# Phase 2 tail: closed-form second norm for the second token block, and a new interleaving of its residual adds, transposes, modulates and splits

A Trainium2 kernel in Tile, reviewed for correctness before it was run.

## The reference

~~~python
import jax, jax.numpy as jnp
from jax import lax
import numpy as np
D_MODEL = 2048
BATCH = 1
SEQ = 256
DEPTH = 1
CTX_LEN = 256
GRID_W = 64
HG_HEADS = 8
HG_KEY_DIM = 128
HG_VAL_DIM = 128
HG_KEY_WIDTH = HG_HEADS * HG_KEY_DIM
HG_WIDTH = HG_HEADS * HG_VAL_DIM
CONV_CH = D_MODEL - HG_WIDTH
CONV_GROUPS = 8
CONV_WIDTH = 31
CHUNK = 64
D_FF = 5632
FFN_CONV = 3
N_MOD = 6
EPS = 1e-6
LN_EPS = 1e-5
IN_SIZES = (HG_KEY_WIDTH, HG_KEY_WIDTH, HG_KEY_WIDTH, HG_WIDTH, HG_WIDTH, CONV_CH, CONV_CH)
IN_COLS = sum(IN_SIZES)
kernel_name = "hgrn2_conformer_hybrid_dit"
def rms_norm(x, w):
    xf = x.astype(jnp.float32)
    y = xf * lax.rsqrt(jnp.mean(xf * xf, axis=-1, keepdims=True) + EPS)
    return (y * w.astype(jnp.float32)).astype(x.dtype)
def modulate(h, shift, scale):
    return h * (1 + scale) + shift
def dwconv1d(x, w, b):
    k, ch = w.shape
    pad = k // 2
    y = lax.conv_general_dilated(x, w[:, None, :].astype(x.dtype), window_strides=(1,),
                                 padding=((pad, pad),), dimension_numbers=('NWC', 'WIO', 'NWC'),
                                 feature_group_count=ch)
    return y + b.astype(x.dtype)
def dwconv2d_grid(x, w, b):
    bsz, length, ch = x.shape
    rows = length // GRID_W
    kh, kw = w.shape[0], w.shape[1]
    xg = x.reshape(bsz, rows, GRID_W, ch)
    y = lax.conv_general_dilated(xg, w[:, :, None, :].astype(x.dtype), window_strides=(1, 1),
                                 padding=((kh // 2, kh // 2), (kw // 2, kw // 2)),
                                 dimension_numbers=('NHWC', 'HWIO', 'NHWC'), feature_group_count=ch)
    return y.reshape(bsz, length, ch) + b.astype(x.dtype)
def group_layer_norm(u, w, b):
    bsz, length, ch = u.shape
    ug = u.astype(jnp.float32).reshape(bsz, length, CONV_GROUPS, ch // CONV_GROUPS)
    mu = jnp.mean(ug, axis=-1, keepdims=True)
    d = ug - mu
    var = jnp.mean(d * d, axis=-1, keepdims=True)
    y = (d * lax.rsqrt(var + LN_EPS)).reshape(bsz, length, ch)
    return (y * w.astype(jnp.float32) + b.astype(jnp.float32)).astype(u.dtype)
def hgrn2_chunk_scan(q, logf, k, v, s0):
    bsz, length, nh, dk = q.shape
    dv = v.shape[-1]
    n = length // CHUNK
    mask = jnp.tril(jnp.ones((CHUNK, CHUNK), dtype=bool))[:, :, None]
    def to_chunks(t):
        return t.reshape(bsz, n, CHUNK, nh, t.shape[-1]).transpose(1, 0, 3, 2, 4)
    def step(state, xs):
        qc, lc, kc, vc = xs
        bcum = jnp.cumsum(lc, axis=-2)
        b_last = bcum[:, :, -1:, :]
        o_inter = jnp.einsum('bhck,bhkv->bhcv', qc * jnp.exp(bcum), state)
        diff = bcum[:, :, :, None, :] - bcum[:, :, None, :, :]
        decay = jnp.exp(jnp.where(mask, diff, -jnp.inf))
        att = jnp.einsum('bhtk,bhsk,bhtsk->bhts', qc, kc, decay)
        o = o_inter + jnp.einsum('bhts,bhsv->bhtv', att, vc)
        new_state = jnp.exp(b_last[:, :, 0, :])[..., None] * state + \
            jnp.einsum('bhck,bhcv->bhkv', kc * jnp.exp(b_last - bcum), vc)
        return new_state, o
    s_fin, o = lax.scan(step, s0, (to_chunks(q), to_chunks(logf), to_chunks(k), to_chunks(v)))
    o = o.transpose(1, 0, 3, 2, 4).reshape(bsz, length, nh, dv)
    return o, s_fin
def hgrn2_direction(q, f_raw, v, lb, s0, reverse):
    if reverse:
        q, f_raw, v = jnp.flip(q, 1), jnp.flip(f_raw, 1), jnp.flip(v, 1)
    lb32 = lb.reshape(HG_HEADS, HG_KEY_DIM).astype(jnp.float32)
    f = lb32 + (1.0 - lb32) * jax.nn.sigmoid(f_raw.astype(jnp.float32))
    o, s_fin = hgrn2_chunk_scan(q.astype(jnp.float32), jnp.log(f), 1.0 - f, v.astype(jnp.float32), s0)
    if reverse:
        o = jnp.flip(o, 1)
    return o, s_fin
def hgrn2_readout(o, g, w):
    o = o * lax.rsqrt(jnp.mean(o * o, axis=-1, keepdims=True) + EPS) * w.astype(jnp.float32)
    bsz, length = o.shape[0], o.shape[1]
    return (o.reshape(bsz, length, HG_WIDTH) * jax.nn.silu(g.astype(jnp.float32))).astype(g.dtype)
def conformer_conv(a, b, conv_w, conv_b, ln_w, ln_b):
    u = a * jax.nn.sigmoid(b)
    u = dwconv1d(u, conv_w, conv_b)
    u = group_layer_norm(u, ln_w, ln_b)
    return jax.nn.silu(u)
def split_columns(p):
    points = []
    s = 0
    for n in IN_SIZES[:-1]:
        s += n
        points.append(s)
    return jnp.split(p, points, axis=-1)
def project(h, w_in):
    q, ff, fb, v, g, a, b = split_columns(h @ w_in)
    bsz, length = h.shape[0], h.shape[1]
    hk = lambda t: t.reshape(bsz, length, HG_HEADS, HG_KEY_DIM)
    hv = lambda t: t.reshape(bsz, length, HG_HEADS, HG_VAL_DIM)
    return hk(jax.nn.silu(q)), hk(ff), hk(fb), hv(v), g, a, b
def token_mixers(h, hc, w_in, lb_f, lb_b, hg_norm_w, conv_w, conv_b, conv_ln_w, conv_ln_b, w_out, ctx_out):
    q, ff, fb, v, g, a, b = project(h, w_in)
    qc, ffc, fbc, vc, gc, ac, bc = project(hc, w_in)
    zero = jnp.zeros((h.shape[0], HG_HEADS, HG_KEY_DIM, HG_VAL_DIM), jnp.float32)
    oc_f, sc_f = hgrn2_direction(qc, ffc, vc, lb_f, zero, False)
    oc_b, sc_b = hgrn2_direction(qc, fbc, vc, lb_b, zero, True)
    o_f, _ = hgrn2_direction(q, ff, v, lb_f, sc_f, False)
    o_b, _ = hgrn2_direction(q, fb, v, lb_b, sc_b, True)
    y = jnp.concatenate([hgrn2_readout(o_f + o_b, g, hg_norm_w),
                         conformer_conv(a, b, conv_w, conv_b, conv_ln_w, conv_ln_b)], axis=-1) @ w_out
    if not ctx_out:
        return y, None
    yc = jnp.concatenate([hgrn2_readout(oc_f + oc_b, gc, hg_norm_w),
                          conformer_conv(ac, bc, conv_w, conv_b, conv_ln_w, conv_ln_b)], axis=-1) @ w_out
    return y, yc
def conv_ffn(h, w_up, cw, cb, w_down, grid):
    gate, val = jnp.split(h @ w_up, 2, axis=-1)
    if grid:
        gate = dwconv2d_grid(gate, cw, cb)
    else:
        gate = dwconv1d(gate, cw[FFN_CONV // 2], cb)
    return (jax.nn.gelu(gate, approximate=False) * val) @ w_down
def setup_inputs(seed: int = 0) -> dict:
    key = jax.random.key(seed)
    ks = jax.random.split(key, 20)
    nrm = lambda k, shape, s: jax.random.normal(k, shape, jnp.float32) * s
    D = D_MODEL
    return {
        "x": nrm(ks[0], (BATCH, SEQ, D), 1.0),
        "c": nrm(ks[1], (BATCH, D), 1.0),
        "ctx": nrm(ks[2], (BATCH, CTX_LEN, D), 1.0),
        "c_ctx": nrm(ks[3], (D,), 1.0),
        "w_mod": nrm(ks[4], (DEPTH, D, N_MOD * D), 0.5 * D ** -0.5),
        "b_mod": nrm(ks[5], (DEPTH, N_MOD * D), 0.02),
        "norm_w": 1.0 + nrm(ks[6], (DEPTH, 4, D), 0.02),
        "w_in": nrm(ks[7], (DEPTH, D, IN_COLS), D ** -0.5),
        "lb_logits": nrm(ks[8], (2, DEPTH, HG_KEY_WIDTH), 1.0),
        "hg_norm_w": 1.0 + nrm(ks[9], (DEPTH, HG_VAL_DIM), 0.02),
        "conv_w": nrm(ks[10], (DEPTH, CONV_WIDTH, CONV_CH), CONV_WIDTH ** -0.5),
        "conv_b": nrm(ks[11], (DEPTH, CONV_CH), 0.02),
        "conv_ln_w": 1.0 + nrm(ks[12], (DEPTH, CONV_CH), 0.02),
        "conv_ln_b": nrm(ks[13], (DEPTH, CONV_CH), 0.02),
        "w_out": nrm(ks[14], (DEPTH, D, D), D ** -0.5),
        "ffn_up": nrm(ks[15], (DEPTH, D, 2 * D_FF), D ** -0.5),
        "ffn_conv_w": nrm(ks[16], (DEPTH, FFN_CONV, FFN_CONV, D_FF), (FFN_CONV * FFN_CONV) ** -0.5),
        "ffn_conv_b": nrm(ks[17], (DEPTH, D_FF), 0.02),
        "ffn_down": nrm(ks[18], (DEPTH, D_FF, D), D_FF ** -0.5),
    }
def reference(x, c, ctx, c_ctx, w_mod, b_mod, norm_w, w_in, lb_logits, hg_norm_w, conv_w, conv_b,
              conv_ln_w, conv_ln_b, w_out, ffn_up, ffn_conv_w, ffn_conv_b, ffn_down):
    p = jax.nn.softmax(lb_logits.astype(jnp.float32), axis=1)
    lbs = jnp.cumsum(p, axis=1) - p[:, :1]
    silu_c = jax.nn.silu(c)
    silu_cc = jax.nn.silu(c_ctx)
    xc = ctx
    for l in range(DEPTH):
        ctx_out = l < DEPTH - 1
        mod = (silu_c @ w_mod[l] + b_mod[l])[:, None, :]
        modc = silu_cc @ w_mod[l] + b_mod[l]
        sh1, sc1, g1, sh2, sc2, g2 = jnp.split(mod, N_MOD, axis=-1)
        sh1c, sc1c, g1c, sh2c, sc2c, g2c = jnp.split(modc, N_MOD, axis=-1)
        h = modulate(rms_norm(x, norm_w[l, 0]), sh1, sc1)
        hc = modulate(rms_norm(xc, norm_w[l, 0]), sh1c, sc1c)
        y, yc = token_mixers(h, hc, w_in[l], lbs[0, l], lbs[1, l], hg_norm_w[l], conv_w[l], conv_b[l],
                             conv_ln_w[l], conv_ln_b[l], w_out[l], ctx_out)
        x = x + g1 * rms_norm(y, norm_w[l, 1])
        h2 = modulate(rms_norm(x, norm_w[l, 2]), sh2, sc2)
        x = x + g2 * rms_norm(conv_ffn(h2, ffn_up[l], ffn_conv_w[l], ffn_conv_b[l], ffn_down[l], True),
                              norm_w[l, 3])
        if ctx_out:
            xc = xc + g1c * rms_norm(yc, norm_w[l, 1])
            h2c = modulate(rms_norm(xc, norm_w[l, 2]), sh2c, sc2c)
            xc = xc + g2c * rms_norm(conv_ffn(h2c, ffn_up[l], ffn_conv_w[l], ffn_conv_b[l], ffn_down[l], False),
                                     norm_w[l, 3])
    return x
_drawn_inputs = setup_inputs
def setup_inputs(seed=0):
    import zlib
    import numpy as np
    out = dict(_drawn_inputs(seed))
    spreads = {}
    factors = {'ctx': 8.0,
     'c_ctx': 8.0,
     'norm_w': 4.092,
     'hg_norm_w': 22.574,
     'conv_b': 35.286,
     'conv_ln_w': 64.0,
     'conv_ln_b': 64.0,
     'ffn_conv_b': 8.0}
    for name, (base, spread) in spreads.items():
        noise = np.random.default_rng([zlib.crc32(name.encode()), seed]).standard_normal(out[name].shape)
        drawn = base * np.exp(spread * noise) if base else spread * noise
        out[name] = __import__('jax').numpy.asarray(drawn.astype(out[name].dtype))
    for name, factor in factors.items():
        out[name] = (out[name] * factor).astype(out[name].dtype)
    return out
~~~

## The kernel before

This version passed the check below.

Parts that the change does not touch are left out, as marked.

~~~python
import numpy as np
import concourse.bacc as bacc
import concourse.bass as bass
import concourse.tile as tile
from concourse import mybir
from concourse.bass_utils import run_bass_kernel_spmd
F32 = mybir.dt.float32
F32R = mybir.dt.float32r
U8 = mybir.dt.uint8
ALU = mybir.AluOpType
AF = mybir.ActivationFunctionType
PSUM = bass.MemoryType.PSUM
P = 128
D = 2048
SEQ = 256
DEPTH = 1
HEADS = 8
HW = 1024
CONVW = 31
DFF = 5632
NFF = DFF // P
KB = D // P
EPS = 1e-6
LN_EPS = 1e-5
TAP = 0.65
ET = mybir.EngineType
P0_ROW = 1
P0_PRIO = 300
P0_X, P0_C = 0, 0
P0_E = 1, 1, 2
GEMV_N = 1
GEMV_CAP = 3
ACT_M = 64
GEMV_H = {"ff": 2, "fb": 0, "q": 1, "b": 1, "a": 0}
GEMV_G = 0.2
GEMV_W = 0.7
WARM2 = 22
G_HEADS = 6
H2_J = 2
P0_ENG = {ET.PE, ET.SP}
Y_DG, Y_CR, Y_CX, Y_O, Y_OT, Y_CT = 18, 7, 6, 2.5, 7, 9
Y_GT, Y_NORM = {2: 14, 3: 14, 4: 5, 5: 5}, 4
WBUF = 2048 + 64
WIDE, NARROW = (0, 0), (16, 16)
LEVELS = (1, 2, 4, 8, 16, 32, 64)
_PCOLS = [
    ("cT", KB),
    ("ccT", KB),
    ("lb", 2 * DEPTH * HEADS),
    ("bmod", 6 * KB),
    ("nw", 4 * KB),
    ("cw", HEADS * CONVW),
    ("cb", HEADS),
    ("lnw", HEADS),
    ("lnb", HEADS),
    ("hgw", 1),
    ("fcw", NFF * 9),
    ("fcb", NFF),
]
_POFF = {}
_n = 0
for _name, _w in _PCOLS:
    _POFF[_name] = (_n, _n + _w)
    _n += _w
NPAR = _n
def _ap(t, off, dims):
    return bass.AP(t.tensor, t.offset + off, [list(t.ap[0])] + [list(d) for d in dims])
class _H2:
    def __init__(self, k, wo, x1):
        self.k, self.nc, self.wo, self.x1 = k, k.nc, wo, x1
        self.ps, self.ht = {}, {}
    def transpose(self, tb, q, dg, bank):
        ps = self.ps[tb, q] = bank("x2T")
        for j in range(4):
            kb = q * 4 + j
            self.nc.tensor.matmul(ps[:, j * P:(j + 1) * P], self.x1[:, tb, kb * P:(kb + 1) * P], dg, start=True,
                                  stop=True)
    def modulate(self, tb, q, act, js=range(4)):
        ps = self.ps[tb, q]
        if 0 in js:
            self.ht[tb, q] = self.wo.tile([P, 4, P], F32, tag="ht2", name="ht2", bufs=3)
        ht = self.ht[tb, q]
        for j in js:
# ... lines 84 to 86 left out
            if act:
                self.nc.scalar.activation(ht[:, j, :], pv, AF.Identity, scale=sc, bias=sh)
            else:
                self.nc.vector.tensor_scalar(ht[:, j, :], pv, sc, sh, op0=ALU.mult, op1=ALU.add)
    def part(self, i, tb, q):
        return self.k.h2[:, q * 4:(q + 1) * 4, i, tb * P:(tb + 1) * P]
    def hi(self, tb, q):
        self.nc.scalar.copy(self.part(0, tb, q), self.ht[tb, q])
    def lo(self, tb, q):
        self.nc.vector.tensor_sub(self.part(1, tb, q), self.ht.pop((tb, q)), self.part(0, tb, q).bitcast(F32))
class _Kernel:
    def __init__(self, tc, a):
# ... lines 99 to 104 left out
    def raw_tile(self, src, prio=600):
        with self.tc.high_priority(prio):
            raw = self.stg.tile([P, 2048], F32, tag="raw", name="raw", bufs=3)
            self.nc.sync.dma_start(raw, src)
        return raw
    def wtile(self, i, prio=600, hi=None, lo=None):
        src, (oh, ol) = self.srcs[i], self.places[i]
        raw = self.raws.pop(0) if self.raws else self.raw_tile(src, prio)
        with self.tc.high_priority(prio):
            if hi is None:
                hi = self.stg.tile([P, WBUF], F32R, tag="whi", name="whi", bufs=3)[:, oh:oh + 2048]
            self.nc.scalar.copy(hi, raw)
            if lo is None:
                lo = self.stg.tile([P, WBUF], F32R, tag="wlo", name="wlo", bufs=3)[:, ol:ol + 2048]
            self.nc.vector.tensor_sub(lo, raw, hi.bitcast(F32))
        return hi, lo
    def start_stream(self, srcs, places):
        self.srcs = srcs
# ... lines 123 to 128 left out
    def take(self, ahead=True):
# ... lines 130 to 132 left out
        if ahead:
            self.stage()
        return cur
    def stage(self):
        room = self.room.pop(0) if self.room else (None, None)
        if self.pos < len(self.srcs):
            self.nxt = self.wtile(self.pos, self.prio, *room)
    def spawn(self, kind, gen):
        old = self.tasks.pop(kind, None)
        if old is not None:
            for _ in old[1]:
                pass
        self.tasks[kind] = [next(gen), gen]
    def tick(self, us):
        for kind in list(self.tasks):
            t = self.tasks[kind]
            t[0] -= us
            while t[0] <= 0:
                w = next(t[1], None)
                if w is None:
                    del self.tasks[kind]
                    break
                t[0] += w
    def finish(self, *kinds):
        for kind in kinds:
            if kind in self.tasks:
                for _ in self.tasks.pop(kind)[1]:
                    pass
    def mm3_w(self, out, hi, lo, xh, xl, kb, start, stop):
        nc = self.nc
        wh = hi[:, kb * P:(kb + 1) * P]
        wl = lo[:, kb * P:(kb + 1) * P]
        nc.tensor.matmul(out, wh, xh, start=start, stop=False)
        nc.tensor.matmul(out, wh, xl, start=False, stop=False)
        nc.tensor.matmul(out, wl, xh, start=False, stop=stop)
    def mm3_x(self, out, hi, lo, xh, xl, kb, start, stop, w=512, tick=True):
        nc = self.nc
        wh = hi[:, kb * w:(kb + 1) * w]
        wl = lo[:, kb * w:(kb + 1) * w]
        nc.tensor.matmul(out, xh, wh, start=start, stop=False)
        nc.tensor.matmul(out, xh, wl, start=False, stop=False)
# ... lines 174 to 179 left out
    def mm_tile(self, name="mm"):
        return self.pmm.tile([P, 512], F32, tag="mm", name=name)
    def ax_tile(self, name="ax"):
        return self.pax.tile([P, 512], F32, tag="ax", name=name)
    def par(self, name, i=0, n=1):
        o = _POFF[name][0]
        return self.params[:, o + i:o + i + n]
    def rsqrt(self, out, t):
        self.nc.gpsimd.tensor_tensor(out, t, self.mhalf[:, :out.shape[-1]], op=ALU.pow)
    def order(self, engines=None):
# ... lines 190 to 195 left out
    def run(self):
        tc, nc, a = self.tc, self.nc, self.a
        def enter(**kw):
            p = tc.tile_pool(**kw)
            return p, p.__enter__()
        def leave(p):
            p.__exit__(None, None, None)
# ... lines 203 to 208 left out
        self.gemv_list = [(s, kb) for s in (2, 3, 4) for kb in range(KB)]
        win = lambda i, h: a["win"][i, h]
        srcs = []
        for h in range(HEADS):
# ... lines 213 to 221 left out
        self.x0 = self.gp.tile([P, 4, 512], F32, tag="x0", name="x0")
        self.big0 = self.gp.tile([P, 4, 512], F32, name="big0")
        self.big = self.gp.tile([P, 2, 4, 512], F32, tag="big", name="big")
        flat = lambda i: (self.big[:, i - 1] if i else self.big0).rearrange("p b c -> p (b c)")
        self.oT = flat(1).rearrange("p (h t) -> p h t", h=HEADS)
        self.yc = flat(2).rearrange("p (h t) -> p h t", h=HEADS)
        self.new_gacc = lambda: flat(0)
        hTp, self.hTp = enter(name="hTp", bufs=1, side="right")
        self.hT = self.hTp.tile([P, KB, 2, 512], F32R, name="hT")
# ... lines 231 to 253 left out
        self.y_hi = yt.tile([P, KB, SEQ], F32R, name="y_hi")
        y_lo = yt.tile([P, KB - HEADS, SEQ], F32R, name="y_lo")
        y_lo2 = self.gp.tile([P, HEADS, SEQ], F32R, tag="x0", name="y_lo2")
# ... lines 257 to 266 left out
        self.h2 = h2.tile([P, KB, 2, SEQ], F32R, name="h2")
        wop, wo = enter(name="wo", bufs=1)
        self.phase2(wo)
        leave(wop)
        leave(ytp)
# ... lines 272 to 274 left out
        self.hid_hi = hid.tile([P, NFF, SEQ], F32R, name="hid_hi")
        self.hid_lo = hid.tile([P, NFF, SEQ], F32R, name="hid_lo")
# ... lines 277 to 289 left out
    def consts(self):
        nc, a, cst = self.nc, self.a, self.cst
        self.params = cst.tile([P, NPAR], F32, name="params")
        nc.sync.dma_start(self.params, a["params"])
        self.ident = cst.tile([P, P], F32, name="ident")
        self.masks = cst.tile([P, 5, 32], U8, name="masks")
        self.onecol = cst.tile([P, 1], F32, name="onecol")
        nc.gpsimd.memset(self.onecol, 1.0)
        self.mhalf = cst.tile([P, 2], F32, name="mhalf")
# ... lines 299 to 301 left out
        mx = cst.tile([P, n], F32, name="lbmx")
# ... lines 303 to 305 left out
        ex = cst.tile([P, DEPTH, n], F32, name="lbex")
# ... lines 307 to 309 left out
        sm = cst.tile([P, n], F32, name="lbsm")
# ... lines 311 to 317 left out
        cum = cst.tile([P, n], F32, name="lbcum")
# ... lines 319 to 321 left out
        self.lb = cst.tile([P, n], F32, name="lbv")
        nc.vector.tensor_sub(self.lb, cum, ex[:, 0, :])
        self.oml = cst.tile([P, n], F32, name="oml")
# ... lines 325 to 327 left out
        self.cs = cst.tile([P, 2 * KB], F32, name="cs")
        nc.scalar.activation(self.cs, cc, AF.Sigmoid)
        nc.vector.tensor_mul(self.cs, cc, self.cs)
        self.bsc1 = cst.tile([P, KB], F32, name="bsc1")
        nc.vector.tensor_scalar_add(self.bsc1, self.par("bmod", KB, KB), 1.0)
        self.ab = cst.tile([P, 2, KB, 2], F32, name="ab")
        self.mc = cst.tile([P, 4, KB], F32, name="mc")
    def late_consts(self):
        self.nc.sync.dma_start(self.ident, self.a["ident"])
    def load_masks(self, p0):
        nc, a = self.nc, self.a
        nm = 5 * 32
        mk = p0.tile([P, nm], F32, tag="mk", name="mk")
        nc.sync.dma_start(mk, a["masks"])
        nc.vector.tensor_copy(self.masks.rearrange("p l s -> p (l s)"), mk)
    def phase0(self, p0, px, srcs):
        nc, a = self.nc, self.a
        x0, big = self.x0, self.big
        rstd = p0.tile([P, 4], F32, name="rstd0")
# ... lines 347 to 353 left out
        def square_x(b, i):
            if i == 0:
                sums[b] = self.sm.tile([P, 5], F32, tag="ss5", name="ss5", bufs=4)
            ss = sums[b][:, i:i + 1]
            src = (x0[:, b, :], self.big0[:, b, :], big[:, :, b, :])[i]
            if i == 0 and b:
                junk = p0.tile([P, 512], mybir.dt.bfloat16, tag="mkv", name="junkv")
                nc.vector.scalar_tensor_tensor(junk, src, 1.0 / D, src, op0=ALU.mult, op1=ALU.mult, accum_out=ss)
            else:
                junk = p0.tile([P, 2, 512], mybir.dt.bfloat16, tag="mk", name="junk")
# ... lines 364 to 374 left out
        vw = self.vx.tile([P, 2, 2, 1024], F32R, tag="vx", name="vw")
        rows = {}
        vt = p0.tile([P, 4, 256], F32, name="vt")
        cz = p0.tile([P, KB, 32], F32, name="cz")
# ... lines 379 to 381 left out
        def gemv_row(q, t):
            if t == 0:
                rows[q] = px.tile([P, 512], F32, tag="row", name="row", bufs=P0_ROW)
            tag, n = (("raw", 3), ("whi", 3), ("wlo", 3))[self.nt % 3]
            self.nt += 1
            w = self.stg.tile([P, 2048 if tag == "raw" else WBUF], F32, tag=tag, name="mraw", bufs=n)[:, 0:2048]
# ... lines 388 to 391 left out
            if t == 3:
                r = p0.tile([P, 512], F32, tag="rows", name="rows")
# ... lines 394 to 396 left out
        def columns(q):
# ... lines 398 to 400 left out
            cv = self.sm.tile([P, 2, 2, 2], F32, tag="cv", name="cv", bufs=2)
            nc.vector.reduce_sum(cv, col.rearrange("p (s j g c) -> p s j c g", s=2, j=2, g=4)[:, :, :, 0:2, :],
                                 axis=mybir.AxisListType.X)
            A = self.ab[:, 1, q * 2:(q + 1) * 2, :]
            B = self.ab[:, 0, q * 2:(q + 1) * 2, :]
# ... lines 406 to 419 left out
        def make_h(q):
            for kb in (2 * q, 2 * q + 1):
                tp = tps.pop(kb)
                ht = p0.tile([P, 512], F32, tag="ht", name="ht", bufs=2)
# ... lines 424 to 428 left out
        def v_raw(n, q):
            raw = p0.tile([P, 1024], F32, tag="vraw", name="vraw", bufs=2)
# ... lines 431 to 463 left out
        def first_m(b, tp):
            ht = p0.tile([P, 2, P], F32, tag="ht", name="ht", bufs=2)
# ... lines 466 to 584 left out
        self.v = self.vx.tile([P, 4, HW], F32, tag="vx", name="v")
# ... lines 586 to 596 left out
    def gemv_tile(self, s, kb):
        nc = self.nc
        w = self.stg.tile([P, 2048], F32, tag="raw", name="graw", bufs=3)
# ... lines 600 to 655 left out
    def head_gemm(self, h):
        st = {}
        for key, n in (("ff", 512), ("fb", 512), ("q", SEQ)):
            st[key] = self.gemm_w(key, self.hT, n)
            self.gemv(GEMV_H[key] + (1 if h == 0 else 0))
        self.spawn("head", self.head(h, st))
    def head(self, h, st):
        nc, hp = self.nc, self.hp
        FF = self.x0[:, 0:2, :]
        att = self.x0[:, 2:4, :].rearrange("p a (b t) -> p (a b) t", t=SEQ)
        KQ = hp.tile([P, 6, SEQ], F32, tag="KQ", name="KQ")
        K, Q, KC = (KQ[:, 4], KQ[:, 1]), (KQ[:, 3], KQ[:, 2]), (KQ[:, 5], KQ[:, 0])
        for d, key in ((1, "ff"), (0, "fb")):
            i = (0 if d == 1 else 1) * HEADS + h
            nc.scalar.activation(FF[:, d, :], st[key], AF.Sigmoid)
            nc.scalar.activation(FF[:, d, :], FF[:, d, :], AF.Identity, scale=self.oml[:, i:i + 1],
                                 bias=self.lb[:, i:i + 1])
            nc.scalar.activation(_ap(KQ, 4 * SEQ if d else SEQ, [[SEQ if d else -SEQ, 2], [1, SEQ]]),
                                 FF[:, d, :].rearrange("p (a t) -> p a t", a=2), AF.Identity, scale=-1.0,
                                 bias=self.onecol)
        qs = hp.tile([P, SEQ], F32, tag="qs", name="qs")
        nc.scalar.activation(qs, st["q"][:, :SEQ], AF.Sigmoid)
        nc.vector.tensor_mul(qs, st["q"][:, :SEQ], qs)
        ks = hp.tile([P, SEQ], F32, tag="ks", name="ks")
        nc.vector.tensor_add(ks, K[0], K[1])
        nc.vector.tensor_mul(_ap(KQ, 3 * SEQ, [[-SEQ, 2], [1, SEQ]]), FF[:, :, 0:SEQ],
                             qs.unsqueeze(1).to_broadcast([P, 2, SEQ]))
        F = FF.rearrange("p a t -> p (a t)")
        toff, tds, tnext = 0, 512, 0
        kq = [(ks, qs)]
        for m in LEVELS:
            nb = SEQ // m
            if m < 32:
                km = hp.tile([P, SEQ], F32, tag="km", name="km", bufs=5)
                qm = hp.tile([P, SEQ], F32, tag="qm", name="qm", bufs=5)
# ... lines 691 to 705 left out
            else:
                t = lambda d, i: F[:, toff + d * tds + i:toff + d * tds + i + 1]
                for i, o in enumerate(range(0, SEQ, 2 * m)):
                    e0, e1 = slice(o, o + m), slice(o + m, o + 2 * m)
                    for x, e, f in ((Q[0], e0, t(0, 2 * i + 1)), (Q[1], e1, t(1, 2 * i)),
                                    (K[0], e0, t(1, 2 * i + 1)), (K[1], e1, t(0, 2 * i))):
                        nc.scalar.activation(x[:, e], x[:, e], AF.Copy, scale=f)
            nc.vector.tensor_mul(_ap(F, tnext, [[nb // 2, 2], [1, nb // 2]]),
                                 _ap(F, toff, [[tds, 2], [2, nb // 2]]),
                                 _ap(F, toff + 1, [[tds, 2], [2, nb // 2]]))
            toff, tds, tnext = tnext, nb // 2, (512 if m == 1 else tnext + nb)
        te = hp.tile([P, 2], F32, tag="te", name="te")
        nc.vector.tensor_copy(te, _ap(F, toff + 1, [[tds - 1, 2]]))
        n = SEQ - 1
        for d, o, i in ((1, 512 + 512 - 1, -1), (0, SEQ, 1)):
            e = _ap(FF, o, [[i, n]])
            nc.vector.tensor_tensor_scan(e, e, e, 1.0, op0=ALU.mult, op1=ALU.bypass)
        for kc, e in ((KC[0][:, 0:n], FF[:, 1, SEQ + 1:2 * SEQ]), (KC[1][:, 1:SEQ], FF[:, 0, SEQ:SEQ + n])):
            nc.vector.tensor_mul(kc, kc, e)
        yield Y_DG
        def keys(ps, col, k, w, q):
            for b in range(2):
# ... lines 728 to 731 left out
        def level(ps, col, li):
            k, q = kq[li]
            keys(ps, col, lambda o: k[:, o:o + 32], 32,
                 lambda o: q[:, (o ^ 32 if li == 6 else o):(o ^ 32 if li == 6 else o) + 32])
        def part(ps, col):
            return ps[:, col:col + 64].rearrange("p (b t) -> p b t", b=2)
        def choose(li, src):
            nc.vector.copy_predicated(diag, self.masks[:, li, :].unsqueeze(1).to_broadcast([P, 2, 32]), src)
# ... lines 740 to 742 left out
        diag = hp.tile([P, 2, 32], F32, tag="diag", name="diag")
        nc.scalar.copy(diag, part(psd, 0))
        for li in range(4):
            choose(li, part(psd, 64 * (li + 1)))
        yield Y_CR
        psc = self.ax_tile("cr")
        for li in (5, 6):
            level(psc, 384 + 64 * (li - 5), li)
        k, q = kq[7]
        keys(psc, 256, lambda o: k[:, o:o + 32], 64, lambda o: q[:, (o & 128) | (~o & 64):((o & 128) | (~o & 64)) + 64])
        keys(psc, 0, lambda o: K[o // P][:, o:o + 32], P, lambda o: Q[1][:, P:SEQ] if o < P else Q[0][:, 0:P])
        choose(4, part(psc, 384))
        for j in range(4):
            r = slice(32 * j, 32 * (j + 1))
            nc.scalar.copy(_ap(att[r], 32 * (j ^ 1), [[SEQ + P, 2], [1, 32]]), part(psc, 448)[r])
        for p, c in ((0, 64), (64, 0)):
            nc.scalar.copy(_ap(att[p:p + 64], c, [[SEQ + P, 2], [1, 64]]),
                           psc[p:p + 64, 256:384].rearrange("p (b t) -> p b t", b=2))
        nc.scalar.copy(_ap(att, P, [[P, 2], [1, P]]), psc[:, 0:SEQ].rearrange("p (b t) -> p b t", b=2))
        for j in range(4):
            r = slice(32 * j, 32 * (j + 1))
            nc.scalar.copy(_ap(att[r], 32 * j, [[SEQ + P, 2], [1, 32]]), diag[r])
        nc.scalar.activation(Q[0][:, 0:P], Q[0][:, 0:P], AF.Copy, scale=te[:, 0:1])
        nc.scalar.activation(Q[1][:, P:SEQ], Q[1][:, P:SEQ], AF.Copy, scale=te[:, 1:2])
        yield Y_CX
        ps = self.ax_tile("cx")
        for sb in range(2):
# ... lines 770 to 772 left out
        nc.scalar.copy(att[:, 2:4, :], ps.rearrange("p (b t) -> p b t", b=2))
        yield Y_O
        ps = self.ax_tile("o")
        for tb in range(2):
# ... lines 777 to 780 left out
    def readout(self, h, ps):
        nc, hp = self.nc, self.hp
        on = hp.tile([P, SEQ], F32, tag="on", name="on")
        ss = self.sm.tile([P, 2], F32, tag="ss", name="ss", bufs=4)
        rs = self.sm.tile([P, 2], F32, tag="rr", name="rr", bufs=4)
        for tb in range(2):
            nc.scalar.activation(on[:, tb * P:(tb + 1) * P], ps[:, tb * P:(tb + 1) * P], AF.Square,
                                 scale=P ** -0.5, accum_out=ss[:, tb:tb + 1])
        nc.vector.tensor_scalar_add(ss, ss, EPS)
        self.rsqrt(rs, ss)
        for tb in range(2):
            nc.scalar.activation(on[:, tb * P:(tb + 1) * P], ps[:, tb * P:(tb + 1) * P], AF.Copy,
                                 scale=rs[:, tb:tb + 1])
        yield Y_OT
        pt = self.ax_tile("oT")
        for tb in range(2):
            nc.tensor.transpose(pt[:, tb * P:(tb + 1) * P], on[:, tb * P:(tb + 1) * P], self.ident)
        nc.scalar.activation(self.oT[:, h, :], pt[:, 0:SEQ], AF.Copy, scale=self.par("hgw"))
    def conv_gemm(self, j):
        st = {}
        for key in ("b", "a"):
            st[key] = self.gemm_w(key, self.hT, SEQ)
            self.gemv(GEMV_H[key])
        self.spawn("conv", self.conv(j, st))
    def conv(self, j, st):
        nc, hp = self.nc, self.hp
        u = hp.tile([P, SEQ], F32, tag="u", name="u", bufs=2)
        nc.scalar.activation(u, st["b"][:, :SEQ], AF.Sigmoid)
        nc.vector.tensor_mul(u, st["a"][:, :SEQ], u)
        acc = [hp.tile([P, SEQ], F32, tag="acc", name="acc", bufs=2) for _ in range(2)]
        c0 = CONVW // 2
        nc.scalar.activation(acc[0], u, AF.Identity, scale=self.par("cw", j * CONVW + c0), bias=self.par("cb", j))
        nc.gpsimd.memset(acc[1], 0.0)
        for i, k in enumerate([k for k in range(CONVW) if k != c0]):
            o = k - c0
            lo, hi = max(0, -o), min(SEQ, SEQ - o)
            d = acc[i & 1][:, lo:hi]
            nc.vector.scalar_tensor_tensor(d, u[:, lo + o:hi + o], self.par("cw", j * CONVW + k), d,
                                           op0=ALU.mult, op1=ALU.add)
            yield TAP
        nc.vector.tensor_add(acc[0], acc[0], acc[1])
        acc = acc[0]
        self.spawn("norm", self.conv_norm(j, acc))
    def conv_norm(self, j, acc):
        nc, hp = self.nc, self.hp
        yield Y_NORM
        ps = self.ax_tile("ct")
        un = hp.tile([P, SEQ], F32, tag="un", name="un", bufs=1)
        st6 = self.sm.tile([P, 2, 6], F32, tag="st6", name="st6", bufs=2)
        mv = self.sm.tile([P, 2, 2], F32, tag="mv", name="mv", bufs=2)
        for tb in range(2):
            sl = slice(tb * P, (tb + 1) * P)
            nc.tensor.transpose(ps[:, sl], acc[:, sl], self.ident)
        for tb in range(2):
            sl = slice(tb * P, (tb + 1) * P)
            nc.vector.bn_stats(st6[:, tb, :], ps[:, sl])
            nc.vector.bn_aggr(mv[:, tb, :], st6[:, tb, :])
        rs = self.sm.tile([P, 2], F32, tag="rr", name="rr", bufs=4)
        nm = self.sm.tile([P, 2], F32, tag="nm", name="nm", bufs=2)
        nc.vector.tensor_scalar_add(mv[:, :, 1], mv[:, :, 1], LN_EPS)
        self.rsqrt(rs, mv[:, :, 1])
        for tb in range(2):
            sl = slice(tb * P, (tb + 1) * P)
            nc.vector.scalar_tensor_tensor(nm[:, tb:tb + 1], mv[:, tb, 0:1], -1.0, rs[:, tb:tb + 1],
                                           op0=ALU.mult, op1=ALU.mult)
            nc.scalar.activation(un[:, sl], ps[:, sl], AF.Identity, scale=rs[:, tb:tb + 1], bias=nm[:, tb:tb + 1])
        yield Y_CT
        pt = self.ax_tile("cT")
        for tb in range(2):
            sl = slice(tb * P, (tb + 1) * P)
            nc.tensor.transpose(pt[:, sl], un[:, sl], self.ident)
        w, b = self.par("lnw", j), self.par("lnb", j)
        if j == HEADS - 1:
            nc.scalar.activation(self.yc[:, j, :], pt[:, 0:SEQ], AF.Silu, scale=w, bias=b)
        else:
            z = hp.tile([P, SEQ], F32, tag="un", name="z", bufs=1)
            nc.scalar.activation(z, pt[:, 0:SEQ], AF.Identity, scale=w, bias=b)
            nc.scalar.activation(self.yc[:, j, :], z, AF.Sigmoid)
            nc.vector.tensor_mul(self.yc[:, j, :], z, self.yc[:, j, :])
    def split(self, hi, lo, src):
        self.nc.scalar.copy(hi, src)
        self.nc.vector.tensor_sub(lo, src, hi.bitcast(F32))
    def g_gemm(self, h):
        nc = self.nc
        ps = self.gemm_w("g", self.hT, SEQ)
        sg = self.hp.tile([P, SEQ], F32, tag="km", name="sg", bufs=5) if h < G_HEADS else self.yc[:, h, :]
        nc.scalar.activation(sg, ps[:, :SEQ], AF.Silu)
        nc.vector.tensor_mul(self.oT[:, h, :], sg, self.oT[:, h, :])
    def phase2(self, wo):
        nc, a = self.nc, self.a
        x1 = self.vx.tile([P, 2, D], F32, tag="vx", name="x1")
        for tb in range(2):
            nc.sync.dma_start(x1[:, tb, :], a["x"][0, tb * P:(tb + 1) * P, :])
        Y = wo.tile([P, 2, D], F32, name="Y")
        G = wo.tile([P, D], F32, name="G")
        ss = wo.tile([P, 2, 4], F32, name="ss2")
        junk = wo.tile([P, 512], mybir.dt.bfloat16, name="junk2", bufs=1)
        self.gate_rows(G, 2)
        def mm(ps, n, i, kq, ops, tb):
            for k4 in range(4):
                kb = kq * 4 + k4
                self.mm3_x(ps, *ops, self.y_hi[:, kb, tb * P:(tb + 1) * P], self.y_lo[kb][:, tb * P:(tb + 1) * P],
                           k4, i == 0 and k4 == 0, i == 3 and k4 == 3)
        def post(ps, n, tb):
            sl = slice(n * 512, (n + 1) * 512)
            nc.scalar.activation(junk, ps, AF.Square, scale=D ** -0.5, accum_out=ss[:, tb, n:n + 1])
            nc.vector.tensor_mul(Y[:, tb, sl], ps, G[:, sl])
        order = (2, 3, 0, 1)
        for n in range(3):
            ps = [self.mm_tile("wo") for _ in range(2)]
            for i, kq in enumerate(order):
                if n == 2 and i == 3:
                    self.room = [tuple(self.h2[:, k:k + 4].rearrange("p k i t -> p (k i t)") for k in (h, h + 4))
                                 for h in (0, 8)]
                    wroom = self.gp.tile([P, 2, 2048], F32R, tag="big", name="wroom")
                    self.room += [(None, None), (wroom[:, 0], wroom[:, 1])]
                ops = self.take()
                for tb in range(2):
                    mm(ps[tb], n, i, kq, ops, tb)
                self.gemv(GEMV_W)
            for tb in range(2):
                post(ps[tb], n, tb)
        part = wo.tile([P, 2], F32, name="part2")
        nc.vector.reduce_sum(part, ss[:, :, 0:3], axis=mybir.AxisListType.X)
        nc.vector.tensor_scalar_add(part, part, EPS)
        self.x1d = self.tc.dram_tile([2, P, D], F32, name="x1d")
        ps = [self.mm_tile("wo") for _ in range(2)]
        ops = []
        for i, kq in enumerate(order):
            ops.append(self.take())
            mm(ps[0], 3, i, kq, ops[i], 0)
            if i == 0:
                while self.gemv_list:
                    self.finish("cols")
                    self.gemv(1)
        self.order({ET.PE, ET.Activation, ET.DVE})
        self.raws += [self.raw_tile(self.srcs[self.pos + i]) for i in (1, 2)]
        h2 = _H2(self, wo, x1)
        chain = self.residual(wo, x1, Y, G, ps[0], ss, part, junk, 0)
        next(chain)
        next(chain)
        next(chain)
        self.finish("cols")
        for i in range(3):
            mm(ps[1], 3, i, order[i], ops[i], 1)
        dg = next(chain)
        h2.transpose(0, 0, dg, self.ax_tile)
        h2.transpose(0, 1, dg, self.ax_tile)
        mm(ps[1], 3, 3, order[3], ops[3], 1)
        h2.transpose(0, 2, dg, self.ax_tile)
        h2.transpose(0, 3, dg, self.ax_tile)
        h2.modulate(0, 0, 0)
        h2.modulate(0, 1, 1)
        h2.hi(0, 1)
        h2.hi(0, 0)
        chain = self.residual(wo, x1, Y, G, ps[1], ss, part, junk, 1)
        next(chain)
        h2.modulate(0, 2, 1)
        next(chain)
        h2.hi(0, 2)
        next(chain)
        h2.lo(0, 0)
        h2.modulate(0, 3, 1)
        h2.hi(0, 3)
        self.keep_warm(WARM2, self.mm_tile("warm"), self.y_hi[:, 0, 0:P], ops[3][0][:, 0:512])
        dg = next(chain)
        h2.lo(0, 1)
        h2.lo(0, 2)
        for q in range(4):
            h2.transpose(1, q, dg, self.mm_tile)
        h2.modulate(1, 0, 0)
        h2.modulate(1, 1, 1, range(0, H2_J))
        h2.hi(1, 0)
        h2.modulate(1, 1, 1, range(H2_J, 4))
        h2.lo(0, 3)
        h2.lo(1, 0)
        h2.hi(1, 1)
        h2.modulate(1, 2, 0)
        h2.lo(1, 1)
        h2.modulate(1, 3, 1)
        h2.hi(1, 2)
        h2.lo(1, 2)
        h2.hi(1, 3)
        h2.lo(1, 3)
        self.order({ET.PE})
    def residual(self, wo, x1, Y, G, ps, ss, part, junk, tb):
        nc = self.nc
        tile1 = lambda name, n=1, bufs=4: wo.tile([P, n], F32, tag=name, name=name, bufs=bufs)
        nc.scalar.activation(junk, ps, AF.Square, scale=D ** -0.5, accum_out=ss[:, tb, 3:4])
        st, rs = tile1("st2"), tile1("rs2")
        nc.vector.tensor_add(st, ss[:, tb, 3:4], part[:, tb:tb + 1])
        self.rsqrt(rs, st)
        nc.vector.tensor_mul(Y[:, tb, 1536:2048], ps, G[:, 1536:2048])
        yield
        s3 = tile1("s3", 4, 2)
        for n in range(4):
            sl = slice(n * 512, (n + 1) * 512)
            nc.vector.scalar_tensor_tensor(x1[:, tb, sl], Y[:, tb, sl], rs, x1[:, tb, sl], op0=ALU.mult, op1=ALU.add)
            nc.scalar.activation(junk, x1[:, tb, sl], AF.Square, scale=D ** -0.5, accum_out=s3[:, n:n + 1])
        nc.sync.dma_start(self.x1d[tb], x1[:, tb, :])
        yield
        st, rs, t = tile1("st2"), tile1("rs2"), tile1("st3", 2)
        nc.vector.tensor_scalar(t[:, 0:1], s3[:, 0:1], s3[:, 1:2], s3[:, 2:3], op0=ALU.add, op1=ALU.add)
        nc.vector.tensor_scalar(st, s3[:, 3:4], t[:, 0:1], EPS, op0=ALU.add, op1=ALU.add)
        self.rsqrt(rs, st)
        yield
        dg = wo.tile([P, P], F32, tag="dg2", name="dg2", bufs=2)
        nc.vector.tensor_scalar_mul(dg, self.ident, rs)
        yield dg
    def phase3(self, up):
        nc = self.nc
        for j in range(NFF):
            ps = self.gemm_w("gate", self.h2, SEQ, j == 0)
            ge = self.gate_conv(up, j, ps)
            if j == 0:
                self.settle()
            self.prio = 600 if j else 0
            ps = self.gemm_w("val", self.h2, SEQ)
            self.prio = 600
            hd = up.tile([P, SEQ], F32, tag="hd", name="hd")
            nc.vector.tensor_mul(hd, ps[:, :SEQ], ge)
            self.split(self.hid_hi[:, j, :], self.hid_lo[:, j, :], hd)
    def settle(self):
        ps = self.ax_tile("warm")
        for i in range(4):
            self.nc.tensor.transpose(ps[:, i * P:(i + 1) * P], self.ident, self.ident)
        self.keep_warm(3, ps, self.h2[:, 0, 0, 0:P], self.h2[:, 0].rearrange("p i t -> p (i t)"))
    def gate_conv(self, up, j, ps):
        nc = self.nc
        g = up.tile([P, 4, 64], F32, tag="gate", name="gate")
        acc = up.tile([P, 4, 64], F32, tag="gacc3", name="gacc3")
        psv = ps[:, :SEQ].rearrange("p (r c) -> p r c", r=4)
        nc.scalar.copy(g, psv)
        nc.scalar.activation(acc, psv, AF.Identity, scale=self.par("fcw", j * 9 + 4), bias=self.par("fcb", j))
        taps = [(dy, dx) for dy in (-1, 0, 1) for dx in (-1, 0, 1) if dy or dx]
        for dy, dx in taps:
            r0, r1 = max(0, -dy), min(4, 4 - dy)
            c0, c1 = max(0, -dx), min(64, 64 - dx)
            o = acc[:, r0:r1, c0:c1]
            nc.vector.scalar_tensor_tensor(o, g[:, r0 + dy:r1 + dy, c0 + dx:c1 + dx],
                                           self.par("fcw", j * 9 + (dy + 1) * 3 + dx + 1), o,
                                           op0=ALU.mult, op1=ALU.add)
        ge = up.tile([P, SEQ], F32, tag="ge", name="ge")
        nc.scalar.activation(ge, acc.rearrange("p r c -> p (r c)"), AF.Gelu)
        return ge
    def phase4(self, dn):
        nc, a = self.nc, self.a
        x1 = dn.tile([P, 2, D], F32, name="x1r")
        Y = dn.tile([P, 2, D], F32, name="Y4")
        ss = dn.tile([P, 2, 4], F32, name="ss4")
        self.new_gacc = lambda: dn.tile([P, D], F32, tag="gacc", name="gacc4")
        self.gemv_list = [(5, kb) for kb in range(KB)]
        NQ = NFF // 4
# ... lines 1034 to 1039 left out
        for n in range(4):
            ps = [self.mm_tile("dn") for _ in range(2)]
            for kq in range(NQ):
                if n == 3 and kq == NQ - 2:
# ... lines 1044 to 1052 left out
                if not self.gemv_list and not self.tasks and G is None:
                    G = dn.tile([P, D], F32, tag="gacc", name="G4")
                    self.gate_rows(G, 5)
                    for tb in range(2):
                        nc.sync.dma_start(x1[:, tb, :], self.x1d[tb])
                        for w in late:
                            nc.vector.tensor_mul(Y[:, tb, w], Y[:, tb, w], G[:, w])
            if n == 3:
                rs = dn.tile([P, 2], F32, name="rs4")
                st = dn.tile([P, 2], F32, name="st4")
                part = dn.tile([P, 2], F32, name="part4")
                nc.vector.reduce_sum(part, ss[:, :, 0:3], axis=mybir.AxisListType.X)
                nc.vector.tensor_scalar_add(part, part, EPS)
            sl = slice(n * 512, (n + 1) * 512)
            for tb in range(2):
                junk = dn.tile([P, 512], F32, tag="junk", name="junk4")
                nc.scalar.activation(junk, ps[tb], AF.Square, scale=D ** -0.5, accum_out=ss[:, tb, n:n + 1])
                if n == 3:
                    nc.vector.tensor_add(st[:, tb:tb + 1], part[:, tb:tb + 1], ss[:, tb, 3:4])
                    self.rsqrt(rs[:, tb:tb + 1], st[:, tb:tb + 1])
                if G is None:
                    nc.vector.tensor_copy(Y[:, tb, sl], ps[tb])
# ... lines 1075 to 1078 left out
        for tb in range(2):
            for n in range(4):
                sl = slice(n * 512, (n + 1) * 512)
                nc.vector.scalar_tensor_tensor(Y[:, tb, sl], Y[:, tb, sl], rs[:, tb:tb + 1], x1[:, tb, sl],
                                               op0=ALU.mult, op1=ALU.add)
                nc.sync.dma_start(a["out"][0, tb * P:(tb + 1) * P, sl], Y[:, tb, sl])
def _col_tiles(w):
    c = w.shape[1] // P
    return np.ascontiguousarray(w.reshape(KB, P, c, P).transpose(2, 1, 0, 3)).reshape(c, P, KB * P)
def _row_tiles(w):
    k, c = w.shape
    t = w.reshape(k // 512, 4, P, c // 512, 512).transpose(3, 0, 2, 1, 4)
    return np.ascontiguousarray(t).reshape(c // 512, k // 512, P, 2048)
def _cols(v):
    v = v.reshape(v.shape[:-1] + (v.shape[-1] // P, P))
    return np.moveaxis(v, -1, 0).reshape(P, -1)
def _pack(inputs):
    w_mod, w_in = inputs["w_mod"][0], inputs["w_in"][0]
# ... lines 1097 to 1101 left out
    a["wm2"] = np.stack([np.ascontiguousarray(w_mod[:, s * D:(s + 1) * D]).reshape(KB, P, D) for s in range(2, 6)])
    sl = lambda i: w_in[:, i * HW:(i + 1) * HW]
    a["wv"] = _row_tiles(sl(3))
    a["win"] = np.stack([_col_tiles(sl(i)) for i in (1, 2, 0, 4, 5, 6)])
# ... lines 1106 to 1122 left out
    }
    a["params"] = np.ascontiguousarray(np.concatenate([parts[n] for n, _ in _PCOLS], axis=1))
    i = np.arange(P)
    a["ident"] = np.eye(P, dtype=np.float32)
    a["masks"] = np.ascontiguousarray(np.stack(
        [((i[:, None] % 32 // (2 * m) == i[None, :32] // (2 * m)) & (i[:, None] % 32 // m != i[None, :32] // m))
         .astype(np.float32) for m in LEVELS[:5]], axis=1)).reshape(P, -1)
    return a
def kernel(**inputs):
    nc = bacc.Bacc("TRN2", target_bir_lowering=False, num_devices=1, dynamic_dma_scratch_size=1024)
    inputs = {k: np.asarray(v) for k, v in inputs.items()}
    arrays = {f"in_{k}_dram": v for k, v in _pack(inputs).items()}
    aps = {k[3:-5]: nc.dram_tensor(k, v.shape, mybir.dt.from_np(v.dtype), kind="ExternalInput").ap()
           for k, v in arrays.items()}
    aps["out"] = nc.dram_tensor("out_0_dram", (1, SEQ, D), F32, kind="ExternalOutput").ap()
    with tile.TileContext(nc) as tc:
        _Kernel(tc, aps).run()
    r = run_bass_kernel_spmd(nc, [arrays], core_ids=[0])
    return r.results[0]["out_0_dram"]
~~~

## The change

The change shortens the chain between the last output-projection matmul and the first FFN matmul. For token block 1, the mean square of x + rs·Y is expanded into mean(x²) + 2·rs·mean(xY) + rs²·mean(Y²). Most of those sums are taken early, so the second rsqrt no longer waits for the four residual adds. `residual2` then yields after each 512-column add, so each transpose, modulate and hi/lo split can follow its own column slice. The PE warm-up filler drops from 22 to 7 because the gap it covers is shorter.

~~~diff
--- before.py
+++ after.py
@@ -33,9 +33,9 @@
 ACT_M = 64
 GEMV_H = {"ff": 2, "fb": 0, "q": 1, "b": 1, "a": 0}
 GEMV_G = 0.2
 GEMV_W = 0.7
-WARM2 = 22
+WARM2 = 7
 G_HEADS = 6
 H2_J = 2
 P0_ENG = {ET.PE, ET.SP}
 Y_DG, Y_CR, Y_CX, Y_O, Y_OT, Y_CT = 18, 7, 6, 2.5, 7, 9
@@ -899,8 +899,21 @@
                     mm(ps[tb], n, i, kq, ops, tb)
                 self.gemv(GEMV_W)
             for tb in range(2):
                 post(ps[tb], n, tb)
+        xy = wo.tile([P, 3, 4], F32, name="xy")
+        for n in range(4):
+            nc.scalar.activation(junk, x1[:, 1, n * 512:(n + 1) * 512], AF.Square, scale=D ** -0.5,
+                                 accum_out=xy[:, 0, n:n + 1])
+        for n in range(3):
+            sl = slice(n * 512, (n + 1) * 512)
+            nc.vector.scalar_tensor_tensor(self.junkv(wo), Y[:, 1, sl], 2.0 / D, x1[:, 1, sl], op0=ALU.mult,
+                                           op1=ALU.mult, accum_out=xy[:, 1, n:n + 1])
+            nc.scalar.activation(junk, Y[:, 1, sl], AF.Square, scale=D ** -0.5, accum_out=xy[:, 2, n:n + 1])
+        xyp = wo.tile([P, 3], F32, name="xyp")
+        nc.vector.reduce_sum(xyp[:, 0:1], xy[:, 0, :], axis=mybir.AxisListType.X)
+        nc.vector.tensor_scalar_add(xyp[:, 0:1], xyp[:, 0:1], EPS)
+        nc.vector.reduce_sum(xyp[:, 1:3], xy[:, 1:3, 0:3], axis=mybir.AxisListType.X)
         part = wo.tile([P, 2], F32, name="part2")
         nc.vector.reduce_sum(part, ss[:, :, 0:3], axis=mybir.AxisListType.X)
         nc.vector.tensor_scalar_add(part, part, EPS)
         self.x1d = self.tc.dram_tile([2, P, D], F32, name="x1d")
@@ -932,36 +945,39 @@
         h2.modulate(0, 0, 0)
         h2.modulate(0, 1, 1)
         h2.hi(0, 1)
         h2.hi(0, 0)
-        chain = self.residual(wo, x1, Y, G, ps[1], ss, part, junk, 1)
+        chain = self.residual2(wo, x1, Y, G, ps[1], ss, part, junk, 1, xy, xyp)
         next(chain)
         h2.modulate(0, 2, 1)
-        next(chain)
         h2.hi(0, 2)
-        next(chain)
-        h2.lo(0, 0)
-        h2.modulate(0, 3, 1)
-        h2.hi(0, 3)
         self.keep_warm(WARM2, self.mm_tile("warm"), self.y_hi[:, 0, 0:P], ops[3][0][:, 0:512])
         dg = next(chain)
+        h2.transpose(1, 0, dg, self.mm_tile)
+        h2.modulate(0, 3, 1, range(0, H2_J))
+        next(chain)
+        h2.transpose(1, 1, dg, self.mm_tile)
+        h2.modulate(1, 0, 0)
+        h2.hi(1, 0)
+        h2.modulate(1, 1, 1)
+        h2.hi(1, 1)
+        h2.modulate(0, 3, 1, range(H2_J, 4))
+        next(chain)
+        h2.transpose(1, 2, dg, self.mm_tile)
+        h2.lo(0, 0)
+        next(chain)
+        h2.transpose(1, 3, dg, self.mm_tile)
+        h2.lo(1, 0)
+        h2.modulate(1, 2, 0)
+        h2.hi(1, 2)
+        h2.hi(0, 3)
         h2.lo(0, 1)
-        h2.lo(0, 2)
-        for q in range(4):
-            h2.transpose(1, q, dg, self.mm_tile)
-        h2.modulate(1, 0, 0)
-        h2.modulate(1, 1, 1, range(0, H2_J))
-        h2.hi(1, 0)
-        h2.modulate(1, 1, 1, range(H2_J, 4))
-        h2.lo(0, 3)
-        h2.lo(1, 0)
-        h2.hi(1, 1)
-        h2.modulate(1, 2, 0)
         h2.lo(1, 1)
         h2.modulate(1, 3, 1)
-        h2.hi(1, 2)
+        h2.hi(1, 3)
+        h2.lo(0, 2)
         h2.lo(1, 2)
-        h2.hi(1, 3)
+        h2.lo(0, 3)
         h2.lo(1, 3)
         self.order({ET.PE})
     def residual(self, wo, x1, Y, G, ps, ss, part, junk, tb):
         nc = self.nc
@@ -986,8 +1002,44 @@
         yield
         dg = wo.tile([P, P], F32, tag="dg2", name="dg2", bufs=2)
         nc.vector.tensor_scalar_mul(dg, self.ident, rs)
         yield dg
+    def junkv(self, wo):
+        return wo.tile([P, 512], mybir.dt.bfloat16, tag="junkv2", name="junkv2")
+    def residual2(self, wo, x1, Y, G, ps, ss, part, junk, tb, xy, xyp):
+        nc = self.nc
+        tile1 = lambda name, n=1, bufs=4: wo.tile([P, n], F32, tag=name, name=name, bufs=bufs)
+        sls = [slice(n * 512, (n + 1) * 512) for n in range(4)]
+        nc.scalar.activation(junk, ps, AF.Square, scale=D ** -0.5, accum_out=ss[:, tb, 3:4])
+        st, rs = tile1("st2"), tile1("rs2")
+        nc.vector.tensor_mul(Y[:, tb, sls[3]], ps, G[:, sls[3]])
+        nc.vector.tensor_add(st, ss[:, tb, 3:4], part[:, tb:tb + 1])
+        self.rsqrt(rs, st)
+        nc.scalar.activation(junk, Y[:, tb, sls[3]], AF.Square, scale=D ** -0.5, accum_out=xy[:, 2, 3:4])
+        nc.vector.scalar_tensor_tensor(self.junkv(wo), Y[:, tb, sls[3]], 2.0 / D, x1[:, tb, sls[3]], op0=ALU.mult,
+                                       op1=ALU.mult, accum_out=xy[:, 1, 3:4])
+        t = tile1("st3", 2)
+        nc.vector.tensor_add(t[:, 0:1], xy[:, 1, 3:4], xyp[:, 1:2])
+        nc.vector.tensor_scalar(t[:, 1:2], xy[:, 2, 3:4], xyp[:, 2:3], rs, op0=ALU.add, op1=ALU.mult)
+        st, rs2 = tile1("st2"), tile1("rs2")
+        nc.vector.tensor_scalar(st, t[:, 1:2], t[:, 0:1], rs, op0=ALU.add, op1=ALU.mult)
+        nc.vector.tensor_scalar(st, st, xyp[:, 0:1], EPS, op0=ALU.add, op1=ALU.max)
+        self.rsqrt(rs2, st)
+        def add(n):
+            nc.vector.scalar_tensor_tensor(x1[:, tb, sls[n]], Y[:, tb, sls[n]], rs, x1[:, tb, sls[n]], op0=ALU.mult,
+                                           op1=ALU.add)
+        yield
+        add(0)
+        dg = wo.tile([P, P], F32, tag="dg2", name="dg2", bufs=2)
+        nc.vector.tensor_scalar_mul(dg, self.ident, rs2)
+        yield dg
+        add(1)
+        yield
+        add(2)
+        yield
+        add(3)
+        nc.sync.dma_start(self.x1d[tb], x1[:, tb, :])
+        yield
     def phase3(self, up):
         nc = self.nc
         for j in range(NFF):
             ps = self.gemm_w("gate", self.h2, SEQ, j == 0)
~~~

## The check

The check is the build for the chip, then a run in the instruction-level simulator with its race detector on. The run must end, and the outputs must be finite and agree with the reference within bounds. The ways it can end:

A. it passes
B. a data race: two accesses to the same memory (SBUF, PSUM or DRAM) that nothing orders, a PSUM bank conflict among them
C. a semaphore race: a wait that different increments can meet, or an increment or clear that is not ordered with a wait and can change what the wait sees
D. deadlock or hang: instructions wait on each other for ever, whether the build finds the cycle, the simulator stops, or the run times out
E. NaN or inf turns up in an output or on the way
F. wrong values: finite, but they differ from the reference by more than the check allows
G. a read of memory that was never written or still holds another tile's data, or an access out of bounds
H. the build refuses the kernel: no space, an operand or instruction that the hardware rules do not allow, or a check of the builder such as low-precision accumulation
I. the chip stops the program with an error

## The review, before the run

**ht2 slots (least trusted).** `modulate` allocates `tag="ht2", name="ht2", bufs=3`, and the diff leaves that line alone. A slot is released only after `lo`, the last reader (`self.ht.pop((tb, q))`). `lo` always runs on DVE.

The old order fitted three slots exactly:
- Blocks (0,0), (0,1) and (0,2) fill them.
- `lo(0,0)` precedes `modulate(0,3)`.
- `lo(0,1)` and `lo(0,2)` precede `modulate(1,0)` and `modulate(1,1)`.
- `lo(0,3)` and `lo(1,0)` precede `modulate(1,2)`.

The new order, by first write:
1. (0,0) on DVE, (0,1) on ACT, (0,2) on ACT. Three slots are taken.
2. `modulate(0,3,1, range(0,H2_J))` on ACT is the fourth tile, with no `lo` emitted yet.
3. `modulate(1,0,0)` on DVE is the fifth.
4. `modulate(1,1,1)` on ACT is the sixth.
5. Only then, after add(2) and `transpose(1,2)`, comes `lo(0,0)` on DVE. `lo(1,0)`, `lo(0,1)` and the rest follow.

Six tiles are live before the first release, against three slots. This section runs after `self.order({ET.PE, ET.Activation, ET.DVE})`. The body of `order` is not shown, but its use and the hand-split modulates indicate that it pins those engines to program order.

Under that rule DVE reaches `modulate(1,0,0)`, whose tile needs a slot. A slot can come only from a `lo` further down the same DVE stream. ACT is likewise stuck at (0,3), which waits for `lo(0,0)` behind that DVE instruction. This is a cycle, and the build should report it. If `order` were only a hint, `lo(0,0)` and `lo(0,1)` are ready and could be hoisted, and the kernel would build.

**Other slots.**
- st2 and rs2 have 4 slots; the two chains use 2 + 2.
- st3 uses 2 of 4, and dg2 uses 2 of 2.
- junkv2 has one slot by the pool default `bufs=1`. Its four tiles are all written on DVE in code order with no later reader, so it is safe.

**PSUM.** The mm tiles are ps[0], ps[1], warm and four x2T. ps[1] is finished by the Square and the Y multiply at the head of `residual2`. `modulate(1,0)` and `modulate(1,1)` precede `transpose(1,2)`, so even a small pool does not cycle here by itself.

**Generator steps.** There are five yields and five `next` calls. add(n) precedes `transpose(1,n)` for n = 0..3, and transpose q reads columns 512q to 512q+511, which is slice q. `dg` is made from rs2 before the first transpose. The store to `x1d[1]` follows add(3).

**Weights parked in h2.** `hi` overwrites ops[0] and ops[1] only after both blocks' matmuls over them have been emitted. `keep_warm` reads ops[3], which is wroom in gp and untouched by h2 writes.

**Uninitialised reads.** xy row 0 has all four columns written. Rows 1 and 2 have columns 0..2 written before `reduce_sum(xyp[:, 1:3], xy[:, 1:3, 0:3])`. Column 3 is written in `residual2` before its reads. x1[:, 1] still holds x when the early sums run.

**Numerics.** Square with scale D^-0.5 gives Y²/D, and 2/D·Y·x gives the cross term. `(Y2*rs + XY)*rs + X2 + EPS` is the correct expansion. The clamp to EPS keeps pow away from negatives. Accumulators are fp32, and the bf16 junk output follows the pattern already in `square_x`.

**Operands.** The pointer scalars in each `tensor_scalar` are all fp32, and rs is [P,1]. All operands start at partition 0.

**Space.** Additions are about 1.1 KiB per partition (junkv2 1024, xy 48, xyp 12). A tally of the visible phase 2 tiles is near 216 KiB of the 224 KiB that the Trainium skill's SBUF page gives, with the DMA scratch set to 1 KiB. It should fit.

**Races.** Dependencies go through Tile tiles, and no manual semaphores are added.

Chances: A 0.20, B 0.02, C 0.01, D 0.67, E 0.01, F 0.03, G 0.01, H 0.04, I 0.01.

Forecast: D.

## The result

The version deadlocked.

~~~text
DeadlockException: Deadlock detected!
Tile whi_7027 (needed by I-7028, InstTensorCopy from kernel.py::116) is waiting for a slot of tag 'whi' (without tag= or offset=, a tile's tag is its name) of pool 'stg' (bufs=3); all of that tag's slots are held by whi_6655, whi_6893, whi_6968.
Tile raw_7222 (needed by I-7223, InstDMACopy from kernel.py::108) is waiting for a slot of tag 'raw' (without tag= or offset=, a tile's tag is its name) of pool 'stg' (bufs=3); all of that tag's slots are held by raw_7025, raw_7094, raw_7153.
Tile ht2_6821 (needed by I-6822, InstActivation from kernel.py::88) is waiting for a slot of tag 'ht2' (without tag= or offset=, a tile's tag is its name) of pool 'wo' (bufs=3); all of that tag's slots are held by ht2_6770, ht2_6775, ht2_6799.
If the tiles on a line above must be live at the same time, raise bufs= for their tag or give some of them another tag.
  line 1190, in kernel: with tile.TileContext(nc) as tc:
~~~

## The repair

A later version passed the same check. Against the failing version:

~~~diff
--- before.py
+++ after.py
@@ -72,19 +72,19 @@
     def transpose(self, tb, q, dg, bank):
         ps = self.ps[tb, q] = bank("x2T")
         for j in range(4):
             kb = q * 4 + j
             self.nc.tensor.matmul(ps[:, j * P:(j + 1) * P], self.x1[:, tb, kb * P:(kb + 1) * P], dg, start=True,
                                   stop=True)
     def modulate(self, tb, q, act, js=range(4)):
         ps = self.ps[tb, q]
         if 0 in js:
-            self.ht[tb, q] = self.wo.tile([P, 4, P], F32, tag="ht2", name="ht2", bufs=3)
+            self.ht[tb, q] = self.wo.tile([P, 4, P], F32, tag="ht2", name="ht2", bufs=5)
         ht = self.ht[tb, q]
         for j in js:
             kb = q * 4 + j
             pv = ps[:, j * P:(j + 1) * P]
             sc, sh = self.k.mc[:, 2, kb:kb + 1], self.k.mc[:, 1, kb:kb + 1]
             if act:
                 self.nc.scalar.activation(ht[:, j, :], pv, AF.Identity, scale=sc, bias=sh)
             else:
                 self.nc.vector.tensor_scalar(ht[:, j, :], pv, sc, sh, op0=ALU.mult, op1=ALU.add)
~~~

## Why

**The fault.** `modulate` takes each `ht2` tile from three slots (`tag="ht2", name="ht2", bufs=3`). Only `lo` ends a tile's use (`self.ht.pop((tb, q))`), and it runs on DVE. The change reordered the `modulate` and `lo` calls in `phase2` but left the slot count at three.

The old order never needed a fourth slot. `lo(0, 0)` came before `modulate(0, 3, 1)`, and `lo(0, 1)` and `lo(0, 2)` came before `modulate(1, 0, 0)` and the first part of `modulate(1, 1, ...)`. The later calls alternate in the same way.

**The new code order:**
1. `modulate(0, 0, 0)`, `modulate(0, 1, 1)` and `modulate(0, 2, 1)` take all three slots.
2. `modulate(0, 3, 1, range(0, H2_J))`, on ACT, needs a fourth.
3. `modulate(1, 0, 0)`, on DVE, needs a fifth.
4. `modulate(1, 1, 1)`, on ACT, needs a sixth.
5. `lo(0, 0)`, on DVE, is the first release.

**The tool's message.** `modulate` creates one tile and then four instructions, so consecutive calls are five numbers apart. `ht2_6770` and `ht2_6775` therefore fit (0,0) and (0,1), the only back-to-back full pair. `ht2_6799` is then (0,2). `ht2_6821` is (0,3), and its first writer I-6822 is an `InstActivation` from line 88, which is the ACT branch of `modulate`.

**The cycle.** The holders (0,0), (0,1) and (0,2) precede the waiter (0,3) in code. Their releases all follow it. ACT at (0,3) waits for `lo(0, 0)`. On DVE, `lo(0, 0)` stands behind `modulate(1, 0, 0)`, which needs its own slot after (0,3) has received one. DVE therefore waits for a release later in its own stream. This wait of (1,0) is not printed; it follows from the order.

**The other two lines** read as consequences. `whi_7027` is written by the `nc.scalar.copy(hi, raw)` of `wtile` and waits for slots that matmuls free. The gate matmuls need `h2`, which is never completed. `raw_7025`, its DMA, `whi_7027` and I-7028 are numbered in the order in which `wtile` makes them, so `raw` backs up behind `whi`. The repair touches neither tag and passes.

**The repair.** The shown diff is one value, `bufs=3` to `bufs=5`, and it cures the fault. (0,3) and (1,0) now get slots at once, so DVE passes `modulate(1, 0, 0)` and reaches `lo(0, 0)`. The sixth tile, (1,1), waits on ACT for that `lo`, and nothing ahead of the `lo` on DVE needs it.

Afterwards `lo(1, 0)` precedes `modulate(1, 2, 0)`, and `lo(0, 1)` and `lo(1, 1)` precede `modulate(1, 3, 1)`. From that point no call needs a sixth slot. If both engines keep program order, four would still fail, because (1,0) would again wait for a later `lo` on DVE (not run).

Each slot is 4 × 128 × 4 = 2048 bytes per partition, so the repair costs 4 KiB, and it fits. The closed-form norm, `residual2`, `junkv`, `xy` and `WARM2` are unchanged by the repair and play no part beyond allowing the new order.

**Not settled.** The body of `order` is left out, so it is an inference that `self.order({ET.PE, ET.Activation, ET.DVE})` keeps `lo(0, 0)` from being hoisted. Keeping three slots by moving the `lo` calls ahead of the modulates should also work, at a possible cost in time (not run).

## On a chip

The build stops, so no program of this version reaches a chip. With the same order and three buffers synchronised by hand it would hang there: the Trainium skill's PSUM page calls the ScalarE and VectorE queues strict FIFO, so VectorE could not pass its stalled modulate to reach the `lo` that frees a buffer.

## The review in hindsight

The review named the cause and chose the right letter. The deciding step listed the `ht2` tiles by first write against `bufs=3` and then asked which engine runs the release: "A slot can come only from a `lo` further down the same DVE stream." It also named the point where ACT stops, (0,3), which is the tile in the tool's message.

It marked its one open premise openly. The body of `order` is left out, and the review said that with `order` as a mere hint the `lo` calls could be hoisted and the kernel would build.

It did not say how many slots the new order needs. "Six tiles are live before the first release" is the count in code order. Taken per engine, the sixth tile is on ACT and may wait for `lo(0, 0)` on DVE, so five slots are enough, and five is the repair's number.

It did not foresee the backed-up `whi` and `raw` streams, which are consequences. Its space, PSUM and generator-step findings agree with the repaired version, which passed with 4 KiB more space and with the PSUM and generator code unchanged.

## What to carry to other kernels

When a change reorders the producers and last readers of a rotating tag, recount the live tiles in the new order against `bufs=`, even though the allocation line is untouched. Where the count fitted exactly before, there is no slack for moving a release past the allocation that used its slot.

Then place each release on its engine. If an allocation on an engine stands ahead of the release it needs in that same engine's ordered stream, the wait is a cycle, while an allocation on another engine may simply wait. When a deadlock message lists several tags, look for the one whose releases sit behind its own waiters; the others may only be backed up behind it.
